# A change to a kernel

A Trainium2 kernel in Tile. Each change is traced through the code before it is run; then its result is given, and at the end why.

## The inputs

From the reference program:

~~~python
D_MODEL = 1024
BATCH = 1
SEQ = 2048
DEPTH = 1
DEC_BATCH = 8
DEC_SEQ = 4
PAST_LEN = 16384
PAGE_SIZE = 128
D_MIX = D_MODEL
D_RWKV = D_MIX // 2
D_POOL = D_MIX - D_RWKV
HEAD_SIZE = 64
N_HEADS = D_RWKV // HEAD_SIZE
D_DECAY_LORA = 64
D_AAA_LORA = 64
POOL_WINDOWS = (2, 4, 8, 16)
N_POOL_GROUPS = len(POOL_WINDOWS)
POOL_GROUP = D_POOL // N_POOL_GROUPS
POOL_BUF = max(POOL_WINDOWS) - 1
D_SHIFT = 3 * D_RWKV + D_DECAY_LORA + D_AAA_LORA
D_IN = D_SHIFT + D_RWKV + 2 * D_POOL
NORM_EPS = 1e-6
GN_EPS = 64e-5
L2_EPS = 1e-12
kernel_name = "hymba_rwkv7_pool_decode_step"
_drawn_inputs = setup_inputs
def setup_inputs(seed: int = 0) -> dict:
    key = jax.random.key(seed)
    ks = jax.random.split(key, 24)
    n = jax.random.normal
    L = DEPTH
    return {
        "x_prompt": n(ks[0], (BATCH, SEQ, D_MODEL), jnp.float32),
        "x_sample": n(ks[1], (DEC_BATCH, DEC_SEQ, D_MODEL), jnp.float32),
        "state_shift": n(ks[2], (L, DEC_BATCH, D_SHIFT), jnp.float32),
        "state_wkv": 0.3 * n(ks[3], (L, DEC_BATCH, N_HEADS, HEAD_SIZE, HEAD_SIZE), jnp.float32),
        "state_pool": n(ks[4], (L, DEC_BATCH, POOL_BUF, D_POOL), jnp.float32),
        "norm_w": 1.0 + 0.05 * n(ks[5], (L, D_MODEL), jnp.float32),
        "w_in": n(ks[6], (L, D_MODEL, D_IN), jnp.float32) * D_MODEL ** -0.5,
        "mu_shift": jax.random.uniform(ks[7], (L, D_SHIFT), jnp.float32),
        "w_decay_b": 0.1 * n(ks[8], (L, D_DECAY_LORA, D_RWKV), jnp.float32) * D_DECAY_LORA ** -0.5,
        "w0": n(ks[9], (L, D_RWKV), jnp.float32),
        "w_aaa_b": 0.5 * n(ks[10], (L, D_AAA_LORA, D_RWKV), jnp.float32) * D_AAA_LORA ** -0.5,
        "a0": 0.1 * n(ks[11], (L, D_RWKV), jnp.float32),
        "k_k": 0.85 + 0.1 * n(ks[12], (L, D_RWKV), jnp.float32),
        "k_a": 1.0 + 0.1 * n(ks[13], (L, D_RWKV), jnp.float32),
        "r_k": 0.1 * n(ks[14], (L, N_HEADS, HEAD_SIZE), jnp.float32),
        "gn_w": 1.0 + 0.05 * n(ks[15], (L, D_RWKV), jnp.float32),
        "gn_b": 0.02 * n(ks[16], (L, D_RWKV), jnp.float32),
        "pool_w": n(ks[17], (L, N_POOL_GROUPS, POOL_GROUP, POOL_GROUP), jnp.float32) * POOL_GROUP ** -0.5,
        "pool_scale": 0.5 + 0.1 * n(ks[18], (L, D_POOL), jnp.float32),
        "w_out": n(ks[19], (L, D_MIX, D_MODEL), jnp.float32) * D_MIX ** -0.5,
        "norm_f": 1.0 + 0.05 * n(ks[20], (D_MODEL,), jnp.float32),
    }
def setup_inputs(seed=0):
    import zlib
    import numpy as np
    out = dict(_drawn_inputs(seed))
    spreads = {}
    factors = {'w_decay_b': 4.87, 'gn_w': 3.021, 'gn_b': 7.329}
    for name, (base, spread) in spreads.items():
        noise = np.random.default_rng([zlib.crc32(name.encode()), seed]).standard_normal(out[name].shape)
        drawn = base * np.exp(spread * noise) if base else spread * noise
        out[name] = __import__('jax').numpy.asarray(drawn.astype(out[name].dtype))
    for name, factor in factors.items():
        out[name] = (out[name] * factor).astype(out[name].dtype)
    return out
~~~

## The kernel

This version passes the check below. Parts that the changes do not touch are left out, as marked.

~~~python
import math
from contextlib import ExitStack
import concourse.bass as bass
import concourse.tile as tile
from concourse import mybir
from concourse.masks import make_identity
from concourse._compat import with_exitstack
F32 = mybir.dt.float32
F32R = mybir.dt.float32r
I32 = mybir.dt.int32
AF = mybir.ActivationFunctionType
ALU = mybir.AluOpType
P = 128
T = 2048
D = 1024
G = 512
NG = T // G
KC = D // P
NPAIR = 4
CH = 64
NCH = G // CH
# ... lines 22 to 28 left out
NS = SB * ST
XB = 12
MU, NW, W0, A0, KK, KA, RK, GW, GB, PSC, NPAR = 0, 13, 21, 25, 29, 33, 37, 41, 45, 49, 53
def rsqrt_newton(nc, pool, out, v, shape, nm, iters=3):
# ... lines 33 to 37 left out
    for _ in range(iters):
# ... lines 39 to 42 left out
def tile_trunk(ctx, tc, xT, xtok, xsT, xstok, par, w_in, wlora, pool_w, w_out, norm_f, st_shift, st_wkv, st_pool,
               y_p, y_s, nsh_p, nwkv_p, npool_p, nsh_s, nwkv_s, npool_s):
    nc = tc.nc
    V, A, PE, GP = nc.vector, nc.scalar, nc.tensor, nc.gpsimd
    mult, add, sub = ALU.mult, ALU.add, ALU.subtract
    cp = ctx.enter_context(tc.tile_pool(name="cp", bufs=1))
    sb = ctx.enter_context(tc.tile_pool(name="sb", bufs=2))
    ps = ctx.enter_context(tc.tile_pool(name="ps", bufs=1, space=bass.MemoryType.PSUM))
    dr = ctx.enter_context(tc.tile_pool(name="dr", bufs=2, space=bass.MemoryType.DRAM))
    do = ctx.enter_context(tc.tile_pool(name="do", bufs=1, space=bass.MemoryType.DRAM))
    def bank(tag, name, bufs, shape=(P, 512)):
        return ps.tile(list(shape), F32, tag=tag, name=name, bufs=bufs)
    ident = cp.tile([P, P], F32, tag="ident", name="ident")
    make_identity(nc, ident)
    ones = cp.tile([P, P], F32, tag="ones", name="ones")
    GP.memset(ones, 1.0)
    bones = cp.tile([P, P], F32, tag="bones", name="bones")
# ... lines 60 to 65 stand in the diff
    dmask = cp.tile([P, 8, 32], F32, tag="dmask", name="dmask")
    GP.memset(dmask, 0.0)
    dm2 = dmask.rearrange("p m t -> p (m t)")
    for q in range(4):
        GP.memset(dm2[32 * q:32 * q + 32, q::36], 1.0)
    cinv = cp.tile([P, 16], F32, tag="cinv", name="cinv")
    for t in range(16):
        GP.memset(cinv[:, t:t + 1], 1.0 / (t + 1))
    pr = cp.tile([P, NPAR], F32, tag="pr", name="pr")
    nc.sync.dma_start(pr, par)
    om = cp.tile([P, 13], F32, tag="om", name="om")
    V.tensor_scalar(out=om, in0=pr[:, MU:MU + 13], scalar1=-1.0, scalar2=1.0, op0=mult, op1=add)
    h0 = cp.tile([P, 8], F32, tag="h0", name="h0")
    V.tensor_scalar(out=h0, in0=pr[:, W0:W0 + 8], scalar1=0.5, scalar2=None, op0=mult)
    nkk = cp.tile([P, 4], F32, tag="nkk", name="nkk")
    V.tensor_scalar(out=nkk, in0=pr[:, KK:KK + 4], scalar1=-0.5, scalar2=None, op0=mult)
    hka = cp.tile([P, 4], F32, tag="hka", name="hka")
    V.tensor_scalar(out=hka, in0=pr[:, KA:KA + 4], scalar1=0.5, scalar2=None, op0=mult)
    oka = cp.tile([P, 4], F32, tag="oka", name="oka")
    V.tensor_scalar(out=oka, in0=pr[:, KA:KA + 4], scalar1=-0.5, scalar2=1.0, op0=mult, op1=add)
    lw = sb.tile([P, 512], F32, tag="t1", name="lw")
    nc.sync.dma_start(lw, wlora[0])
    lwx = sb.tile([P, 512], F32, tag="t1", name="lwx")
    nc.sync.dma_start(lwx, wlora[1])
    lwh = cp.tile([P, 2, 512], F32R, tag="lwh", name="lwh")
    A.activation(lwh[0:64, 0, :], lw[0:64], AF.Copy)
    A.activation(lwh[64:128, 0, :], lwx[64:128], AF.Copy)
    A.activation(lwh[0:64, 1, :], lwx[0:64], AF.Copy)
    A.activation(lwh[64:128, 1, :], lw[64:128], AF.Copy)
    lwl = cp.tile([P, 512], F32R, tag="lwl", name="lwl")
    V.tensor_tensor(out=lwl[0:64], in0=lw[0:64], in1=lwh[0:64, 0, :].bitcast(F32), op=sub)
    V.tensor_tensor(out=lwl[64:128], in0=lw[64:128], in1=lwh[64:128, 1, :].bitcast(F32), op=sub)
    pw = cp.tile([P, 4, P], F32, tag="pw", name="pw")
    nc.sync.dma_start(pw, pool_w)
    carry = cp.tile([P, 13], F32, tag="carry", name="carry")
    V.memset(carry, 0.0)
    pcarry = cp.tile([P, 4, 15], F32, tag="pcarry", name="pcarry")
    V.memset(pcarry, 0.0)
    sst = cp.tile([P, NPAIR, 2, CH], F32, tag="sst", name="sst")
    V.memset(sst[64:128], 0.0)
    lam2 = []
    for i in range(2):
        l = cp.tile([P, NCH, CH + 1], F32, tag=f"lam{i}", name=f"lam{i}")
# ... lines 109 to 111 left out
    spr = cp.tile([P, NM, NS], F32, tag="spr", name="spr")
# ... lines 113 to 115 left out
        V.tensor_tensor(out=sm[:n, :k], in0=ss[:n, :k, 0], in1=ss[:n, :k, 1], op=add)
        V.tensor_scalar(out=sm[:n, :k], in0=sm[:n, :k], scalar1=1.0 / D, scalar2=NORM_EPS, op0=mult, op1=add)
        rsqrt_newton(nc, sb, rs[:n, :k], sm[:n, :k], [n, k], nm)
        return rs
    def sumsq(x, out, nm):
        j = sb.tile([P, 512], mybir.dt.bfloat16, tag="tmp", name=f"junk_{nm}", bufs=3)
        A.activation(j[:x.shape[0]], x, AF.Square, accum_out=out)
    def split_x(kc, x_kc, rb, hi, lo, nm):
        xn = sb.tile([P, 512], F32, tag="xn", name=f"xn_{nm}_{kc}")
        n = x_kc.shape[-1]
        V.scalar_tensor_tensor(out=xn[:, :n], in0=x_kc, scalar=pr[:, NW + kc:NW + kc + 1], in1=rb, op0=mult, op1=mult)
        xv = xn[:, :n]
        if len(hi.shape) == 3:
            xv = xv.rearrange("p (a b) -> p a b", a=2)
        A.activation(hi, xv, AF.Copy)
        V.tensor_tensor(out=lo, in0=xv, in1=hi.bitcast(F32), op=sub)
    def bcast_rows(rs, cols, n, nm):
        rb = bank("mm", f"rb_{nm}", 2)
        for i in range(cols):
            dg = sb.tile([P, P], F32, tag="sn", name=f"dg_{nm}_{i}")
            V.tensor_scalar(out=dg[:n, :n], in0=ident[:n, :n], scalar1=rs[:n, i:i + 1], scalar2=None, op0=mult)
            PE.matmul(rb[:, i * n:(i + 1) * n], ones[:n, :], dg[:n, :n], start=True, stop=True)
        rbs = sb.tile([P, cols * n], F32, tag=f"rbs{cols}", name=f"rbs_{nm}", bufs=1)
        A.activation(rbs, rb[:, :cols * n], AF.Copy)
        return rbs
    def stats(g, ret):
# ... lines 142 to 154 left out
        if g == NG - 1:
            yield
            ret["rbs"] = yield from one(xstok, NS, 1, "s")
            ret["sxr"] = sb.tile([P, KC, NS], F32, tag="sxr", name="sxr", bufs=1)
            nc.sync.dma_start(ret["sxr"], xsT)
    def prep_x(g, st, xs, kcs):
        last = g == NG - 1
        n = G + NS if last else G
        for kc in kcs:
            xr = sb.tile([P, 512], F32, tag="xr", name=f"xr_{g}_{kc}")
            nc.sync.dma_start(xr, xT[kc, :, g * G:(g + 1) * G])
            hi = sb.tile([P, n], F32R, tag="xh", name=f"xh_{g}_{kc}", bufs=XB)
            lo = sb.tile([P, n], F32R, tag="xl", name=f"xl_{g}_{kc}", bufs=XB)
            halves = lambda t: t.rearrange("p (a b) -> p a b", a=2)
            tok = (lambda t: halves(t)[:, :, 0:256]) if last else (lambda t: t)
            split_x(kc, xr, st["rb"], tok(hi), tok(lo), f"g{g}")
            if last:
                split_x(kc, st["sxr"][:, kc, :], st["rbs"], halves(hi)[:, :, 256:272], halves(lo)[:, :, 256:272], "s")
            xs.append((hi, lo))
            yield
    def proj(g, m, xs):
        raw = sb.tile([P, KC, P], F32, tag="wr", name=f"wr_{g}_{m}")
        nc.sync.dma_start(raw, w_in[m])
        hi = sb.tile([P, KC, P], F32R, tag="wh", name=f"wh_{g}_{m}")
        lo = sb.tile([P, KC, P], F32R, tag="wl", name=f"wl_{g}_{m}")
        A.activation(hi, raw, AF.Copy)
        V.tensor_tensor(out=lo, in0=raw, in1=hi.bitcast(F32), op=sub)
        last = g == NG - 1
        segs = []
        w = 272 if last else 512
        for s in range(2 if last else 1):
            pp = bank("pp", f"pp_{g}_{m}_{s}", 2)
            c = slice(s * w, (s + 1) * w)
            for kc in range(KC):
# ... lines 189 to 195 stand in the diff
                A.activation(spr[:, m, 16 * s:16 * s + 16], pp[:, 256:272], AF.Copy)
                segs.append((pp, 256 * s, 256))
            else:
                segs.append((pp, 0, G))
        return segs
    def shift(g, m, segs, tag, bufs=2):
        t1 = sb.tile([P, 512], F32, tag="t1", name=f"t1_{g}_{m}")
        o = sb.tile([P, 512], F32, tag=tag, name=f"{tag}_{g}_{m}", bufs=bufs)
        mu = pr[:, MU + m:MU + m + 1]
        for pp, a, n in segs:
            e = a + n
            A.activation(t1[:, a:e], pp[:, :n], AF.Identity, scale=om[:, m:m + 1])
            V.scalar_tensor_tensor(out=o[:, a + 1:e], in0=pp[:, 0:n - 1], scalar=mu, in1=t1[:, a + 1:e],
                                   op0=mult, op1=add)
            V.scalar_tensor_tensor(out=o[:, a:a + 1], in0=carry[:, m:m + 1], scalar=mu, in1=t1[:, a:a + 1],
                                   op0=mult, op1=add)
            V.tensor_copy(carry[:, m:m + 1], pp[:, n - 1:n])
        return o
    def lora_in(g, pp):
        xs = shift(g, 12, pp, "tmp", 3)
        sw = sb.tile([P, 512], F32R, tag="sw", name=f"sw_{g}", bufs=1)
        sa = sb.tile([P, 512], F32R, tag="sa", name=f"sa_{g}", bufs=1)
        th = sb.tile([P, 512], F32, tag="t1", name=f"lth_{g}")
        A.activation(th[0:64], xs[0:64], AF.Tanh)
        A.activation(sw[0:64], th[0:64], AF.Copy)
        V.tensor_tensor(out=sw[64:128], in0=th[0:64], in1=sw[0:64].bitcast(F32), op=sub)
        A.activation(sa[64:128], xs[64:128], AF.Copy)
        V.tensor_tensor(out=sa[0:64], in0=xs[64:128], in1=sa[64:128].bitcast(F32), op=sub)
        return sw, sa
    def lora_out(g, j, w, st):
        z = bank("mm", f"z_{g}_{j}_{w}", 2)
        c = slice(j * P, (j + 1) * P)
        PE.matmul(z, lwh[:, w, c], st, start=True, stop=False)
        r = slice(64 * w, 64 * w + 64)
        PE.matmul(z, lwl[r, c], st[r], start=False, stop=True)
        t = sb.tile([P, 512], F32, tag=f"th{w}", name=f"th{w}_{g}_{j}", bufs=1)
        A.activation(t, z, AF.Tanh, scale=0.5, bias=h0[:, 4 * w + j:4 * w + j + 1])
        return t
    def gate(g, m, segs, tag):
        t1 = sb.tile([P, 512], F32, tag="t1", name=f"gt_{g}_{m}")
        sg = sb.tile([P, 512], F32, tag=tag, name=f"{tag}_{g}_{m}", bufs=2 if tag == "sg" else 1)
        for pp, a, n in segs:
            A.activation(t1[:, a:a + n], pp[:, :n], AF.Tanh, scale=0.5)
            V.scalar_tensor_tensor(out=sg[:, a:a + n], in0=t1[:, a:a + n], scalar=1.0, in1=pp[:, :n], op0=add, op1=mult)
        return sg
# ... lines 241 to 246 stand in the diff
        for _ in range(n):
            if not q:
                return
            try:
                next(q[0])
            except StopIteration:
                q.pop(0)
    def drain(lane):
# ... lines 255 to 266 stand in the diff
        ths = lora_out(g, j, 0, sw)
        tha = lora_out(g, j, 1, sa)
        V.tensor_scalar(out=ths, in0=ths, scalar1=0.5, scalar2=0.5, op0=mult, op1=add)
        cs = sb.tile([P, 512], F32, tag="cs", name=f"cs_{nm}", bufs=1)
        V.tensor_tensor_scan(out=cs, data0=rmask.rearrange("p c t -> p (c t)"), data1=ths, initial=0.0,
                             op0=mult, op1=add)
        lam = lam2[(g * NPAIR + j) % 2]
        A.activation(lam[:, :, 1:], c3(cs), AF.Exp, scale=-DECAY_C)
        A.activation(cs, cs, AF.Exp, scale=DECAY_C)
        lc = sb.tile([P, 2, NCH], F32, tag="lc", name=f"lc_{nm}", bufs=3)
        for h in range(2):
            A.activation(lc[64:128, h, :], lam[64 * h:64 * h + 64, :, CH], AF.Copy)
        u["lc"] = lc
        k = shift(g, 4 + j, (yield from proj(g, 4 + j, xs)), "kps", 1)
        while alive[0] >= 2:
            for l in ("prod", "solve", "chain"):
# ... lines 283 to 289 stand in the diff
                               in1=lam[:, :, 0:CH], op0=mult, op1=mult)
# ... lines 291 to 302 stand in the diff
        for h in range(2):
            for b in range(2):
                nc.sync.dma_start(dS[b, h:h + 1],
                                    sqs[64 * h:64 * h + 1].rearrange("p (c b t) -> p b c t", b=2, t=32)[:, b])
        r = shift(g, j, (yield from proj(g, j, xs)), "rps", 1)
        V.tensor_tensor(out=AR[:, 1, :, 64:128], in0=c3(r), in1=lam[:, :, 1:], op=mult)
# ... lines 309 to 322 stand in the diff
        if j == NPAIR - 1 and g < NG - 1:
            drain("x")
            lanes["x"].append(prep_x(g + 1, nst, nxs, range(XB - KC, KC)))
        yield from pool_out(g, j, xs, d)
        u["sg"] = gate(g, 13 + j, (yield from proj(g, 13 + j, xs)), "sg")
    def products(g, j, u):
        nm = f"{g}_{j}"
        AR, BK = u["AR"], u["BK"]
        for _ in range(2):
# ... lines 332 to 359 stand in the diff
    def solve(g, j, u):
        nm = f"{g}_{j}"
        HT, dS = u["HT"], u["dS"]
        dA = dr.tile([2, 16, 32, 32], F32, tag="dA", name=f"dA_{nm}")
        TT = HT.rearrange("i h c t -> i (h c) t")
        for b in range(2):
            nc.sync.dma_start(dA[b].rearrange("p i t -> i p t"), TT[32 * b:32 * b + 32, :, 32 * b:32 * b + 32])
        L = sb.tile([P, 32, 32], F32, tag="L", name=f"L_{nm}", bufs=1)
        a2 = sb.tile([P, 32], F32, tag="a2", name=f"a2_{nm}")
        for q in range(4):
            nc.sync.dma_start(a2[32 * q:32 * q + 32], dS.rearrange("b h c t -> (b h c) t"))
            nc.sync.dma_start(L[32 * q:32 * q + 32], dA.rearrange("b p i t -> (b p) i t"))
        for _ in range(3):
            yield
        V.tensor_scalar(out=a2, in0=a2, scalar1=L2_EPS, scalar2=None, op0=add)
        V.reciprocal(a2, a2)
        GP.tensor_tensor(out=L, in0=L, in1=a2.unsqueeze(1).broadcast_to([P, 32, 32]), op=mult)
        X = sb.tile([P, 8, 32], F32, tag="X", name=f"X_{nm}", bufs=1)
        GP.tensor_tensor(out=X, in0=dmask, in1=a2.unsqueeze(1).broadcast_to([P, 8, 32]), op=mult)
        for i in range(31):
            n, w = i // 4 + 1, 31 - i
            tm = sb.tile([P, 80], F32, tag="Xt", name=f"Xt_{nm}_{i}")
            tm = tm[:, :n * w].rearrange("p (n w) -> p n w", w=w)
            GP.tensor_tensor(out=tm, in0=X[:, :n, i:i + 1].broadcast_to([P, n, w]),
                            in1=L[:, i:i + 1, i + 1:].broadcast_to([P, n, w]), op=mult)
            GP.tensor_tensor(out=X[:, :n, i + 1:], in0=X[:, :n, i + 1:], in1=tm, op=add)
            if i % 4 == 3:
                yield
        dX = dr.tile([2, 16, 8, 4, 32], F32, tag="dX", name=f"dX_{nm}")
        for q in range(4):
            nc.sync.dma_start(dX.rearrange("b p m q t -> q (b p) m t")[q], X[32 * q:32 * q + 32])
        GP.memset(TT[32:64, :, 0:32], 0.0)
# ... lines 392 to 398 stand in the diff
        yield
        q1 = bank("mm", f"q1_{nm}", 2, (P, 16, 32))
        for p in range(16):
            PE.matmul(q1[32:64, p, :], TT[0:32, p, 32:64], T11[:, p, :], start=True, stop=True)
        qs = sb.tile([64, 16, 32], F32, tag="tmp", name=f"qs_{nm}", bufs=3)
        A.activation(qs[32:64], q1[32:64], AF.Copy)
        yield
        q2 = bank("mm", f"q2_{nm}", 2, (P, 16, 32))
        for p in range(16):
            PE.matmul(q2[0:32, p, :], qs[32:64, p, :], TT[32:64, p, 32:64], start=True, stop=True)
        A.activation(TT[0:32, :, 32:64], q2[0:32], AF.Copy)
        lanes["chain"].append(pair_chain(g, j, u))
# ... lines 411 to 426 stand in the diff
        for cc in range(NCH):
            c2, c = divmod(cc, 2)
            sv = cur[:, c]
            if cc == NCH - 1:
                dst = sst[64:128, j]
            elif c == 0:
                dst = cur[64:128, 1, :, 0, :]
# ... lines 434 to 440 stand in the diff
            A.activation(pc, ch[0:64, 0], AF.Copy)
            yield
            for h in range(2):
                PE.matmul(ch[64:128, 1, h, :], HT[0:64, h, cc, :], pc[:, h, :], start=True, stop=True)
            A.activation(sv[64:128, :, 1, :], ch[64:128, 1], AF.Copy)
            yield
            for h in range(2):
                PE.matmul(ch[64:128, 2, h, :], BKt[:, h, cc, :], sv[:, h, 1, :], start=True, stop=True)
# ... lines 449 to 458 stand in the diff
        bs = sb.tile([P, 8, 6], F32, tag="bs", name=f"bs_{nm}")
        for i in range(k):
            V.bn_stats(out=bs[:n, i, :], in_=Y[:, i, :])
        st = sb.tile([P, 4, 8], F32, tag="st", name=f"st_{nm}")
        mean, dif, var, rs = (st[:n, i, :k] for i in range(4))
        b = bs[:n, :k]
        V.tensor_tensor(out=mean, in0=b[:, :, 1], in1=b[:, :, 4], op=add)
        V.tensor_tensor(out=dif, in0=b[:, :, 1], in1=b[:, :, 4], op=sub)
        V.tensor_tensor(out=var, in0=b[:, :, 2], in1=b[:, :, 5], op=add)
        V.tensor_tensor(out=dif, in0=dif, in1=dif, op=mult)
        V.scalar_tensor_tensor(out=var, in0=dif, scalar=16.0, in1=var, op0=mult, op1=add)
        V.tensor_scalar(out=var, in0=var, scalar1=1.0 / 64, scalar2=GN_EPS, op0=mult, op1=add)
        V.tensor_scalar(out=mean, in0=mean, scalar1=0.5, scalar2=None, op0=mult)
        rsqrt_newton(nc, sb, rs, var, [n, k], nm)
        V.tensor_tensor(out=yn, in0=Y, in1=mean.unsqueeze(2).broadcast_to([n, k, 64]), op=sub)
        V.tensor_tensor(out=yn, in0=yn, in1=rs.unsqueeze(2).broadcast_to([n, k, 64]), op=mult)
    def pair_back(g, j, u, Y):
        nm = f"{g}_{j}"
        yn = sb.tile([P, 8, 64], F32, tag="tmp", name=f"yn_{nm}", bufs=3)
# ... lines 478 to 484 stand in the diff
        V.scalar_tensor_tensor(out=o1, in0=tr, scalar=pr[:, GW + j:GW + j + 1], in1=u["bv"], op0=mult, op1=add)
        og = sb.tile([P, 512], F32, tag="og", name=f"og_{nm}", bufs=1)
        V.scalar_tensor_tensor(out=og, in0=o1, scalar=pr[:, GB + j:GB + j + 1], in1=u["sg"], op0=add, op1=mult)
        nc.sync.dma_start(o_d[j, :, g * G:(g + 1) * G], og)
        alive[0] -= 1
    def pool_sums(gi, ext, n, mk):
        w = WINS[gi]
        src, lo, width = ext, 0, 1
        while width < w:
            need = 15 - (w - 2 * width)
            m = 15 + n - need
            dst = mk(m)
            a = need - lo
            V.tensor_tensor(out=dst, in0=src[..., a:a + m], in1=src[..., a - width:a - width + m], op=add)
            src, lo, width = dst, need, 2 * width
        return src
    def pool_in(g, i, xs):
        nm = f"{g}_{i}"
        w = WINS[i]
        pp = yield from proj(g, 17 + i, xs)
        ue = sb.tile([P, 15 + G], F32, tag="ue", name=f"ue_{nm}", bufs=1)
        V.tensor_copy(ue[:, 0:15], pcarry[:, i, :])
        for q, a, n in pp:
            A.activation(ue[:, 15 + a:15 + a + n], q[:, :n], AF.Copy)
        V.tensor_copy(pcarry[:, i, :], ue[:, G:])
        cnt = [0]
        def mk(m):
            cnt[0] += 1
            t = sb.tile([P, 15 + G], F32, tag="tmp", name=f"us_{nm}_{cnt[0]}", bufs=3)
# ... lines 514 to 516 left out
        if g == 0:
            V.tensor_scalar(out=tot[:, w - 1:], in0=tot[:, w - 1:], scalar1=1.0 / w, scalar2=None, op0=mult)
            V.tensor_tensor(out=tot[:, :w - 1], in0=tot[:, :w - 1], in1=cinv[:, :w - 1], op=mult)
            V.tensor_tensor(out=d, in0=tot, in1=ue[:, 15:], op=sub)
        else:
            V.scalar_tensor_tensor(out=d, in0=tot, scalar=1.0 / w, in1=ue[:, 15:], op0=mult, op1=sub)
        return d
    def pool_out(g, i, xs, d):
        nm = f"{g}_{i}"
        sg = gate(g, 21 + i, (yield from proj(g, 21 + i, xs)), "th0")
        po = bank("mm", f"po_{nm}", 2)
        PE.matmul(po, pw[:, i, :], d, start=True, stop=True)
        og = sb.tile([P, 512], F32, tag="og", name=f"ogp_{nm}", bufs=1)
        V.scalar_tensor_tensor(out=og, in0=po, scalar=pr[:, PSC + i:PSC + i + 1], in1=sg, op0=mult, op1=mult)
# ... lines 531 to 537 stand in the diff
    slab = {"at": 0, "n": 0}
    def F(shape, nm):
        n = math.prod(shape[1:])
        if slab["at"] + n > slab["n"]:
            t, slab["n"], k = slabs.pop(0)
            slab["t"] = sb.tile([P, slab["n"]], F32, tag=t, name="slab_" + nm, bufs=k)
            slab["at"] = 0
        v = slab["t"][:shape[0], slab["at"]:slab["at"] + n]
        slab["at"] += n
        d = "abcd"[:len(shape) - 1]
        if len(shape) == 2:
            return v
        return v.rearrange(f"p ({' '.join(d)}) -> p {' '.join(d)}", **{x: y for x, y in zip(d, shape[1:])})
    def sample(ret):
# ... lines 552 to 574 left out
        V.tensor_tensor(out=pv, in0=pv, in1=p13, op=sub)
        V.tensor_tensor(out=pv, in0=pv, in1=b32(pr[:, MU:MU + 13], 13), op=mult)
        V.tensor_tensor(out=pv, in0=pv, in1=p13, op=add)
# ... lines 578 to 582 left out
        for w in range(2):
            z = bank("mm", f"s_z{w}", 2)
            rr = slice(64 * w, 64 * w + 64)
            for j in range(4):
                PE.matmul(z[:, j * NS:(j + 1) * NS], lw[rr, j * P:(j + 1) * P], lx[rr], start=True, stop=True)
# ... lines 588 to 594 left out
        ths, tha = th
        V.tensor_scalar(out=ths, in0=ths, scalar1=0.5, scalar2=0.5, op0=mult, op1=add)
# ... lines 597 to 600 left out
        cs = F([P, 4, NS], "s_cs")
        fl = lambda ap: ap.rearrange("p a b -> p (a b)")
        V.tensor_tensor_scan(out=fl(cs), data0=fl(rm), data1=fl(ths), initial=0.0, op0=mult, op1=add)
        lam = F([P, 4, SB, ST + 1], "s_lam")
        V.memset(lam, 1.0)
        A.activation(lam[:, :, :, 1:], seq(cs), AF.Exp, scale=-DECAY_C)
        A.activation(cs, cs, AF.Exp, scale=DECAY_C)
        yield
        lc = F([64, 4, 2, SB], "s_lc")
        for h in range(2):
            A.activation(lc[:, :, h, :], lam[64 * h:64 * h + 64, :, :, ST], AF.Copy)
        yield
        AR = F([P, 4, 2, NS], "s_AR")
        BK = F([P, 4, 2, NS], "s_BK")
        t = F([P, 4, NS], "s_t")
        kk = F([P, 4, NS], "s_kk")
        V.tensor_tensor(out=kk, in0=k, in1=b32(pr[:, KK:KK + 4], 4), op=mult)
        V.tensor_tensor(out=seq(AR[:, :, 0, :]), in0=seq(kk), in1=lam[:, :, :, 0:ST], op=mult)
        V.tensor_tensor(out=seq(AR[:, :, 1, :]), in0=seq(r), in1=lam[:, :, :, 1:], op=mult)
        V.tensor_tensor(out=kk, in0=kk, in1=kk, op=mult)
        V.tensor_tensor(out=cs, in0=k, in1=cs, op=mult)
        V.tensor_tensor(out=t, in0=tha, in1=b32(nkk, 4), op=mult)
        V.tensor_tensor(out=t, in0=t, in1=b32(nkk, 4), op=add)
        V.tensor_tensor(out=BK[:, :, 0, :], in0=cs, in1=t, op=mult)
        V.tensor_tensor(out=t, in0=tha, in1=b32(hka, 4), op=mult)
        V.tensor_tensor(out=t, in0=t, in1=b32(oka, 4), op=add)
        V.tensor_tensor(out=BK[:, :, 1, :], in0=cs, in1=t, op=mult)
        yield
        pd = F([P, 4, NS], "s_pd")
        V.tensor_tensor(out=pd, in0=AR[:, :, 1, :], in1=BK[:, :, 1, :], op=mult)
        V.tensor_tensor(out=pd, in0=pd, in1=b32(pr[:, RK:RK + 4], 4), op=mult)
        bo = bank("mm", "s_bo", 2)
        PE.matmul(bo[:, :4 * NS], bones, fl(pd), start=True, stop=True)
        bv = F([P, 4, NS], "s_bv")
        V.tensor_tensor(out=bv, in0=bo[:, :4 * NS].rearrange("p (j n) -> p j n", n=NS), in1=v, op=mult)
# ... lines 636 to 638 left out
        for h in range(2):
            A.activation(A2[:, :, h], AR[64 * h:64 * h + 64], AF.Copy)
            A.activation(B2[:, :, h], BK[64 * h:64 * h + 64], AF.Copy)
        yield
        dn = bank("mm", "s_dn", 2)
        for j in range(4):
            PE.matmul(dn[0:NS, 2 * j:2 * j + 2], kk[:, j, :], bones[:, 0:128:64], start=True, stop=True)
        dd = F([32, 8], "s_dd")
        V.tensor_scalar(out=dd, in0=dn[0:NS, 0:8], scalar1=L2_EPS, scalar2=None, op0=add)
# ... lines 648 to 650 left out
        for s, nm in ((0, "s_Ab"), (1, "s_Ak")):
            pa = bank("mm", nm + "p", 2, (P, 8, 2, NS))
            for j in range(4):
                for h in range(2):
                    PE.matmul(pa[0:NS, 2 * j + h], B2[:, j, h, s, :], A2[:, j, h].rearrange("p a n -> p (a n)"),
                              start=True, stop=True)
            a = F([32, 8, 2, NS], nm)
            V.tensor_tensor(out=a, in0=pa[0:NS],
                            in1=bm.rearrange("p s b t -> p s (b t)").unsqueeze(1).broadcast_to([32, 8, 2, NS]),
                            op=mult)
            am.append(a)
# ... lines 662 to 673 stand in the diff
        A.activation(bt, tr[0:64], AF.Copy)
        yield
        p1 = bank("mm", "s_p1", 2, (P, 8, SB, 2, ST))
        for hd in range(8):
            s0 = sb.tile([64, SB, 64], F32, tag="SV", name=f"s_s0_{hd}")
            nc.sync.dma_start(s0, st_wkv[:, hd])
            for b in range(SB):
                PE.matmul(p1[0:64, hd, b], s0[:, b, :], A2[:, hd // 2, hd % 2, :, b * ST:(b + 1) * ST],
                          start=True, stop=True)
        yield
        p1s = F([64, 8, 2, SB, ST], "s_p1s")
        for i in range(2):
# ... lines 686 to 692 stand in the diff
        d64 = dd.unsqueeze(2).broadcast_to([32, 8, 64])
        P0 = F([32, 8, 64], "s_P0")
        A.activation(P0, pp[0:NS], AF.Copy)
        sa = F([32, 8, 64], "s_sa")
# ... lines 697 to 709 stand in the diff
            PE.matmul(Y[0:NS, hd, :], Ab[:, hd, 1, :], sa[:, hd, :], start=False, stop=True)
        yield
        bq3 = bq.unsqueeze(2).broadcast_to([32, SB, 64])
        for hd in range(8):
            rh = sb.tile([64, SB, 64], F32, tag="vps", name=f"s_rh_{hd}")
            V.tensor_tensor(out=rh[0:32], in0=sa[:, hd:hd + 1, :].broadcast_to([32, SB, 64]), in1=bq3, op=mult)
            V.tensor_tensor(out=rh[32:64], in0=vt[:, hd:hd + 1, :].broadcast_to([32, SB, 64]), in1=bq3, op=mult)
            un = bank("mm", f"s_un{hd}", 2, (P, SB, 64))
            PE.matmul(un[0:64], bt[:, hd, :], rh, start=True, stop=True)
            s0 = sb.tile([64, SB, 64], F32, tag="SV", name=f"s_s1_{hd}")
            nc.sync.dma_start(s0, st_wkv[:, hd])
            V.tensor_tensor(out=s0, in0=un[0:64], in1=s0, op=add)
            V.tensor_tensor(out=s0, in0=s0, in1=lc[:, hd // 2, hd % 2, :].unsqueeze(2).broadcast_to([64, SB, 64]),
                            op=mult)
            nc.sync.dma_start(nwkv_s[:, hd], s0)
            yield
        yield
# ... lines 727 to 733 stand in the diff
        o4 = og[:, 0:4, :]
        V.tensor_tensor(out=o4, in0=tr[:, :4 * NS].rearrange("p (j n) -> p j n", n=NS), in1=b32(pr[:, GW:GW + 4], 4),
                        op=mult)
        V.tensor_tensor(out=o4, in0=o4, in1=b32(pr[:, GB:GB + 4], 4), op=add)
        V.tensor_tensor(out=o4, in0=o4, in1=bv, op=add)
        yield
        ues = [F([P, 2, SB, 15 + ST], f"s_ue{i}") for i in range(2)]
        pst = F([P, 4, SB, 15], "s_ps")
        nc.sync.dma_start(pst, st_pool)
        for i, ue in enumerate(ues):
            V.tensor_copy(ue[:, :, :, 0:15], pst[:, 2 * i:2 * i + 2])
# ... lines 745 to 747 left out
        po = bank("mm", "s_po", 2)
        for i in range(4):
# ... lines 750 to 756 left out
            V.scalar_tensor_tensor(out=d, in0=tot, scalar=1.0 / WINS[i], in1=ue[:, :, 15:], op0=mult, op1=sub)
            yield
            PE.matmul(po[:, i * NS:(i + 1) * NS], pw[:, i, :], d.rearrange("p b t -> p (b t)"), start=True, stop=True)
        V.tensor_tensor(out=og[:, 4:8, :], in0=po[:, :4 * NS].rearrange("p (j n) -> p j n", n=NS),
                        in1=b32(pr[:, PSC:PSC + 4], 4), op=mult)
        yield
        sg = F([P, 8, NS], "s_sg")
        for o, m in ((0, 13), (4, 21)):
            A.activation(sg[:, o:o + 4, :], spr[:, m:m + 4, :], AF.Tanh, scale=0.5)
            V.scalar_tensor_tensor(out=sg[:, o:o + 4, :], in0=sg[:, o:o + 4, :], scalar=1.0, in1=spr[:, m:m + 4, :],
                                   op0=add, op1=mult)
        V.tensor_tensor(out=og, in0=og, in1=sg, op=mult)
        ret["s"] = og
        yield
# ... lines 771 to 777 stand in the diff
                raw = sb.tile([P, 512], F32, tag="xr", name=f"wo_{c}_{n}")
                nc.sync.dma_start(raw, w_out[c, :, n * 512:(n + 1) * 512])
                if n == 0 or c < XB - 8:
                    hi = sb.tile([P, 512], F32R, tag="xh", name=f"woh_{c}_{n}", bufs=XB)
                    lo = sb.tile([P, 512], F32R, tag="xl", name=f"wol_{c}_{n}", bufs=XB)
                else:
                    hi, lo = spots[2 * (c - XB + 8):2 * (c - XB + 8) + 2]
                A.activation(hi, raw, AF.Copy)
                V.tensor_tensor(out=lo, in0=raw, in1=hi.bitcast(F32), op=sub)
                out[c, n] = (hi, lo)
        return out
    def out_tile(o, res, dst, n, wo, nm):
        hi = sb.tile([P, KC, P], F32R, tag="wh", name=f"oh_{nm}")
        lo = sb.tile([P, KC, P], F32R, tag="wl", name=f"ol_{nm}")
        A.activation(hi[:, :, :n], o, AF.Copy, scale=0.5)
        V.scalar_tensor_tensor(out=lo[:, :, :n], in0=o, scalar=0.5, in1=hi[:, :, :n].bitcast(F32), op0=mult, op1=sub)
        x = sb.tile([P, D], F32, tag="AR", name=f"xo_{nm}")
        nc.sync.dma_start(x[:n], res)
        ss = sb.tile([P, 4, 2], F32, tag="ss", name=f"ss_{nm}")
        for f in range(2):
            pp = bank("pp", f"po_{nm}_{f}", 2)
            for c in range(8):
# ... lines 800 to 806 stand in the diff
            sumsq(x[:n, f * 512:(f + 1) * 512], ss[:n, 0, f:f + 1], f"{nm}_{f}")
        rs = rstd_of(ss, n, 1, nm)
        for f in range(2):
            c = slice(f * 512, (f + 1) * 512)
            V.scalar_tensor_tensor(out=x[:n, c], in0=x[:n, c], scalar=rs[:n, 0:1], in1=nf[f][:n], op0=mult, op1=mult)
        nc.sync.dma_start(dst, x[:n])
    def main():
        st, xs = {}, []
        for _ in stats(0, st):
            pass
        for _ in prep_x(0, st, xs, range(KC)):
            pass
        for g in range(NG):
            nst, nxs = {}, []
            lst = lora_in(g, (yield from proj(g, 12, xs)))
            for j in range(NPAIR):
                if g < NG - 1:
                    if j == 1:
                        lanes["x"].append(stats(g + 1, nst))
                    if j == 3:
                        lanes["x"].append(prep_x(g + 1, nst, nxs, range(XB - KC)))
# ... lines 828 to 830 left out
        drain("prod")
# ... lines 832 to 835 left out
    for f, t in enumerate(("kps", "rps")):
        nf.append(sb.tile([P, 512], F32, tag=t, name=f"nf{f}", bufs=1))
# ... lines 838 to 840 left out
    def outs():
        for i in range(T // P):
            o = sb.tile([P, KC, P], F32, tag="wr", name=f"oi_{i}")
            if i >= T // P - 4:
                drain("solve")
                while alive[0]:
                    step("chain")
# ... lines 848 to 855 left out
    def tail():
        drain("solve")
# ... lines 858 to 864 left out
def kernel(x_prompt, x_sample, state_shift, state_wkv, state_pool, norm_w, w_in, mu_shift, w_decay_b, w0, w_aaa_b, a0,
# ... lines 866 to 876 left out
    ins = {
        "xT": c(xp.T).reshape(KC, P, T),
        "xtok": c(xp),
        "xsT": c(xs.reshape(NS, KC, P).transpose(2, 1, 0)),
        "xstok": c(xs),
        "par": par,
        "w_in": c(a(w_in)[0].reshape(KC, P, NM, P).transpose(2, 1, 0, 3)),
# ... lines 884 to 896 left out
    args = [nc.dram_tensor("in_" + n, v.shape, mybir.dt.from_np(v.dtype), kind="ExternalInput").ap()
            for n, v in ins.items()]
# ... lines 899 to 901 left out
    r = run_bass_kernel_spmd(nc, [{"in_" + n: v for n, v in ins.items()}], core_ids=[0]).results[0]
# ... lines 903 to 913 left out
~~~

## The check

Each version is built for the chip and then run in the instruction-level simulator with its race detector on. The run must end, and the outputs must be finite and agree with the reference within bounds. A version can fail by a data race, a semaphore race, a deadlock, NaN or inf, wrong values, a read of memory that it has not written, or a refusal by the build. The simulator fills memory that was never written with NaN and refuses most reads of bytes that still belong to an earlier tile. Tile gives a tile its slot at its first write; tiles of one tag take their slots in the order in which the code first writes them, while other ready work may be reordered; a deadlock over slots is found when the kernel is built.

## Change 1, to the kernel above

~~~diff
--- before.py
+++ after.py
@@ -60,6 +60,8 @@
     GP.memset(bones, 0.0)
     for h in range(2):
         GP.memset(bones[64 * h:64 * h + 64, 64 * h:64 * h + 64], 1.0)
+    bonr = cp.tile([P, P], F32R, tag="bonr", name="bonr")
+    A.activation(bonr, bones, AF.Copy)
     rmask = cp.tile([P, NCH, CH], F32, tag="rmask", name="rmask")
     GP.memset(rmask, 1.0)
     GP.memset(rmask[:, :, 0:1], 0.0)
@@ -189,7 +191,7 @@
                 xh, xl = xs[kc]
                 PE.matmul(pp[:, :w], hi[:, kc, :], xh[:, c], start=(kc == 0), stop=False)
                 PE.matmul(pp[:, :w], hi[:, kc, :], xl[:, c], start=False, stop=False)
-                PE.matmul(pp[:, :w], lo[:, kc, :], xh[:, c], start=False, stop=(kc == KC - 1))
+                mark[0] = PE.matmul(pp[:, :w], lo[:, kc, :], xh[:, c], start=False, stop=(kc == KC - 1))
                 if kc % (4 if last else 2) == (3 if last else 1):
                     yield
             if last:
@@ -241,6 +243,7 @@
     def c3(ap):
         return ap.rearrange("p (c t) -> p c t", t=CH)
     alive = [0]
+    mark = [None]
     lanes = {"prod": [], "solve": [], "chain": [], "x": [], "tail": []}
     def step(lane, n=1):
         q = lanes[lane]
@@ -255,12 +258,22 @@
         while lanes[lane]:
             step(lane)
     def run(gen):
-        for i, _ in enumerate(gen):
-            step("prod")
-            step("solve")
-            step("chain", 2)
+        for _ in gen:
+            with tc.issue_after(mark[0].ins):
+                step("prod")
+                step("solve")
+                step("chain", 2)
             step("x")
             step("tail")
+    def head_sums(x, nm):
+        hi = sb.tile([P, 512], F32R, tag="tmp", name=f"h_{nm}", bufs=3)
+        A.activation(hi, x, AF.Copy)
+        lo = sb.tile([P, 512], F32R, tag="hl", name=f"l_{nm}", bufs=1)
+        V.tensor_tensor(out=lo, in0=x, in1=hi.bitcast(F32), op=sub)
+        s = bank("mm", nm, 2)
+        PE.matmul(s, bonr, hi, start=True, stop=False)
+        PE.matmul(s, bonr, lo, start=False, stop=True)
+        return s
     def pair_front(g, j, xs, nxs, lst, nst, u):
         nm = f"{g}_{j}"
         sw, sa = lst
@@ -283,7 +296,7 @@
                 step(l)
         alive[0] += 1
         AR = sb.tile([P, 2, NCH, P], F32, tag="AR", name=f"AR_{nm}")
-        BK = sb.tile([P, 2, NCH, P], F32, tag="BK", name=f"BK_{nm}", bufs=1)
+        BK = sb.tile([P, NCH, P], F32, tag="BK", name=f"BK_{nm}", bufs=1)
         kk2 = sb.tile([P, 512], F32, tag="tmp", name=f"kk2_{nm}", bufs=3)
         A.activation(kk2, k, AF.Square, scale=pr[:, KK + j:KK + j + 1])
         V.scalar_tensor_tensor(out=AR[:, 1, :, 0:64], in0=c3(k), scalar=pr[:, KK + j:KK + j + 1],
@@ -291,12 +304,10 @@
         V.tensor_tensor(out=cs, in0=k, in1=cs, op=mult)
         ab = sb.tile([P, 512], F32, tag="tmp", name=f"ab_{nm}", bufs=3)
         A.activation(ab, tha, AF.Identity, scale=nkk[:, j:j + 1], bias=nkk[:, j:j + 1])
-        V.tensor_tensor(out=BK[:, 1, :, 64:128], in0=c3(cs), in1=c3(ab), op=mult)
+        V.tensor_tensor(out=BK[:, :, 64:128], in0=c3(cs), in1=c3(ab), op=mult)
         A.activation(tha, tha, AF.Identity, scale=hka[:, j:j + 1], bias=oka[:, j:j + 1])
-        V.tensor_tensor(out=BK[:, 1, :, 0:64], in0=c3(cs), in1=c3(tha), op=mult)
-        nc.sync.dma_start(BK[64:128, 0], BK[0:64, 1])
-        sq = bank("mm", f"sq_{nm}", 2)
-        PE.matmul(sq, bones, kk2, start=True, stop=True)
+        V.tensor_tensor(out=BK[:, :, 0:64], in0=c3(cs), in1=c3(tha), op=mult)
+        sq = head_sums(kk2, f"sq_{nm}")
         sqs = sb.tile([P, 512], F32, tag="tmp", name=f"sqs_{nm}", bufs=3)
         A.activation(sqs, sq, AF.Copy)
         dS = dr.tile([2, 2, NCH, 32], F32, tag="dS", name=f"dS_{nm}")
@@ -309,14 +320,13 @@
         nc.sync.dma_start(AR[64:128, 0], AR[0:64, 1])
         prod = sb.tile([P, 512], F32, tag="tmp", name=f"prod_{nm}", bufs=3)
         V.scalar_tensor_tensor(out=c3(prod), in0=AR[:, 1, :, 64:128], scalar=pr[:, RK + j:RK + j + 1],
-                               in1=BK[:, 1, :, 0:64], op0=mult, op1=mult)
+                               in1=BK[:, :, 0:64], op0=mult, op1=mult)
         u.update(AR=AR, BK=BK, dS=dS)
         lanes["prod"].append(products(g, j, u))
         d = yield from pool_in(g, j, xs)
         v = shift(g, 8 + j, (yield from proj(g, 8 + j, xs)), "vps", 2)
         u["v"] = v
-        bo = bank("mm", f"bo_{nm}", 2)
-        PE.matmul(bo, bones, prod, start=True, stop=True)
+        bo = head_sums(prod, f"bo_{nm}")
         bv = sb.tile([P, 512], F32, tag="bv", name=f"bv_{nm}")
         V.tensor_tensor(out=bv, in0=bo, in1=v, op=mult)
         u["bv"] = bv
@@ -332,28 +342,28 @@
             yield
         HT = sb.tile([P, 2, NCH, 64], F32, tag="HT", name=f"HT_{nm}")
         BKt = sb.tile([P, 2, NCH, 64], F32, tag="BKt", name=f"BKt_{nm}")
-        for c2 in range(NCH // 2):
-            pa = bank("pa", f"pa_{nm}_{c2}", 1, (P, 2, 2, P))
+        for b in range(2):
+            cr = slice(4 * b, 4 * b + 4)
             for h in range(2):
-                for c in range(2):
-                    cc = 2 * c2 + c
-                    PE.matmul(pa[:, h, c, :], BK[64:128, h, cc, :], AR[64:128, h, cc, :], start=True, stop=True)
-            cr = slice(2 * c2, 2 * c2 + 2)
-            A.activation(HT[0:64, :, cr, :], pa[64:128, :, :, 0:64], AF.Copy)
-            A.activation(HT[64:128, :, cr, :], pa[64:128, :, :, 64:128], AF.Copy)
-            A.activation(AR[0:64, :, cr, :], pa[0:64], AF.Copy)
-            yield
+                pa = bank("pt", f"pa_{nm}_{b}_{h}", 2, (P, 4, P))
+                hr = slice(64 * h, 64 * h + 64)
+                for c in range(4):
+                    PE.matmul(pa[:, c, :], BK[hr, 4 * b + c, :], AR[hr, 1, 4 * b + c, :], start=True, stop=True)
+                A.activation(HT[0:64, h, cr, :], pa[64:128, :, 0:64], AF.Copy)
+                A.activation(HT[64:128, h, cr, :], pa[64:128, :, 64:128], AF.Copy)
+                A.activation(AR[0:64, h, cr, :], pa[0:64], AF.Copy)
+                yield
         v = AR[0:64].rearrange("p h c (s t) -> p (h c) s t", s=2)
         GP.affine_select(out=v, in_=v, pattern=[[0, 2 * NCH], [1, 2], [1, 64]], compare_op=ALU.is_ge, fill=0.0,
                          base=-1, channel_multiplier=-1)
         v = HT[64:128].rearrange("p h c t -> p (h c) t")
         GP.affine_select(out=v, in_=v, pattern=[[0, 2 * NCH], [1, 64]], compare_op=ALU.is_ge, fill=0.0,
                          base=0, channel_multiplier=-1)
-        for h in range(2):
-            tr = bank("tr", f"trb_{nm}_{h}", 1, (P, NCH, 64))
-            for c in range(NCH):
-                PE.transpose(tr[:, c, :], BK[64:128, h, c, :], ident[64:128, 64:128])
-            A.activation(BKt[:, h], tr, AF.Copy)
+        for b in range(2):
+            tr = bank("pt", f"trb_{nm}_{b}", 2, (P, 4, 2, 64))
+            for c in range(4):
+                PE.transpose(tr[:, c].rearrange("p h k -> p (h k)"), BK[:, 4 * b + c, :], ident)
+            A.activation(BKt[:, :, 4 * b:4 * b + 4, :].rearrange("p h c k -> p c h k"), tr, AF.Copy)
             yield
         u.update(HT=HT, BKt=BKt)
         lanes["solve"].append(solve(g, j, u))
@@ -392,7 +402,7 @@
         for b in range(2):
             nc.sync.dma_start(TT[32 * b:32 * b + 32, :, 32 * b:32 * b + 32],
                                 dX[b].rearrange("p m q t -> (m q) p t"))
-        for _ in range(3):
+        for _ in range(20):
             yield
         T11 = sb.tile([32, 16, 32], F32, tag="tmp", name=f"T11_{nm}", bufs=3)
         V.transpose(T11, TT[0:32, :, 0:32])
@@ -411,16 +421,13 @@
     def pair_chain(g, j, u):
         nm = f"{g}_{j}"
         AR, HT, BKt, lc, v = u["AR"], u["HT"], u["BKt"], u["lc"], u["v"]
-        Y = bank("py", f"Y_{nm}", 1, (P, NCH // 2, 2, 64))
+        Y = sb.tile([P, NCH // 2, 2, 64], F32, tag="yt", name=f"Y_{nm}", bufs=1)
         def stacks(c2):
             s = sb.tile([P, 2, 2, 2, 64], F32, tag="SV", name=f"SV_{nm}_{c2}")
-            tr = bank("tr", f"trv_{nm}_{c2}", 1, (P, 4, 64))
+            tr = bank("pt", f"trv_{nm}_{c2}", 2, (P, 2, 64))
+            PE.transpose(tr.rearrange("p h v -> p (h v)"), v[:, c2 * P:(c2 + 1) * P], ident)
             for c in range(2):
-                cc = 2 * c2 + c
-                PE.transpose(tr[0:64, 2 * c:2 * c + 2].rearrange("p h v -> p (h v)"),
-                             v[:, cc * CH:(cc + 1) * CH], ident)
-            A.activation(s[0:64].rearrange("p c h s v -> p (c h) s v"),
-                         tr[0:64].unsqueeze(2).broadcast_to([64, 4, 2, 64]), AF.Copy)
+                A.activation(s[0:64, c], tr[64 * c:64 * c + 64].unsqueeze(2).broadcast_to([64, 2, 2, 64]), AF.Copy)
             return s
         cur = stacks(0)
         A.activation(cur[64:128, 0, :, 0, :], sst[64:128, j], AF.Copy)
@@ -434,7 +441,7 @@
             else:
                 cur = stacks(c2 + 1)
                 dst = cur[64:128, 0, :, 0, :]
-            ch = bank("ch", f"ch_{nm}_{cc}", 1, (P, 4, 2, 64))
+            ch = bank("ch", f"ch_{nm}_{cc}", 2, (P, 4, 2, 64))
             for h in range(2):
                 PE.matmul(ch[0:64, 0, h, :], AR[:, h, cc, 0:64], sv[:, h, 0, :], start=True, stop=True)
             pc = sb.tile([64, 2, 64], F32, tag="pc", name=f"pc_{nm}_{cc}")
@@ -449,10 +456,10 @@
             sn = sb.tile([P, 2, 64], F32, tag="sn", name=f"sn_{nm}_{cc}")[64:128]
             V.tensor_tensor(out=sn, in0=ch[64:128, 2], in1=sv[64:128, :, 0, :], op=add)
             V.tensor_tensor(out=dst, in0=sn, in1=lc[64:128, :, cc:cc + 1].broadcast_to([64, 2, 64]), op=mult)
-            yo = slice(64 * c, 64 * c + 64)
             for h in range(2):
-                PE.matmul(Y[yo, c2, h, :], AR[:, h, cc, 64:128], sv[:, h, 0, :], start=True, stop=False)
-                PE.matmul(Y[yo, c2, h, :], HT[64:128, h, cc, :], sv[64:128, h, 1, :], start=False, stop=True)
+                PE.matmul(ch[64:128, 0, h, :], AR[:, h, cc, 64:128], sv[:, h, 0, :], start=True, stop=False)
+                PE.matmul(ch[64:128, 0, h, :], HT[64:128, h, cc, :], sv[64:128, h, 1, :], start=False, stop=True)
+            A.activation(Y[64 * c:64 * c + 64, c2], ch[64:128, 0], AF.Copy)
             yield
         yield from pair_back(g, j, u, Y)
     def group_norm(Y, yn, n, k, nm):
@@ -478,7 +485,7 @@
         group_norm(Y.rearrange("p a h v -> p (a h) v"), yn, P, 8, nm)
         for _ in range(3):
             yield
-        tr = bank("tr", f"try_{nm}", 1)
+        tr = bank("pt", f"try_{nm}", 2)
         for i in range(4):
             PE.transpose(tr[:, i * P:(i + 1) * P], yn[:, 2 * i:2 * i + 2, :].rearrange("p h v -> p (h v)"), ident)
         o1 = sb.tile([P, 512], F32, tag="o1", name=f"o1_{nm}", bufs=1)
@@ -531,7 +538,7 @@
         nc.sync.dma_start(o_d[4 + i, :, g * G:(g + 1) * G], og)
     def b32(ap, k):
         return ap.unsqueeze(2).broadcast_to([P, k, NS])
-    slabs = [("BKt", 1024, 2), ("BKt", 1024, 2), ("HT", 1024, 2)]
+    slabs = [("BKt", 1024, 2), ("HT", 1024, 2), ("yt", 512, 1)]
     slabs += [(t, 512, b) for t, b in (("xn", 2), ("xn", 2), ("t1", 2), ("t1", 2), ("sw", 1), ("sa", 1), ("th0", 1),
                                        ("th1", 1), ("cs", 1), ("rbs4", 1), ("bv", 2), ("bv", 2), ("sg", 2), ("sg", 2),
                                        ("o1", 1), ("og", 1))]
@@ -662,12 +669,12 @@
         Ab, Ak = am
         yield
         vt = F([32, 8, 64], "s_vt")
-        tr = bank("tr", "s_trv", 1)
+        tr = bank("pt", "s_trv", 2)
         for j in range(4):
             PE.transpose(tr[0:NS, j * P:(j + 1) * P], v[:, j, :], ident)
         A.activation(vt.rearrange("p h v -> p (h v)"), tr[0:NS], AF.Copy)
         bt = F([64, 8, 64], "s_bt")
-        tr = bank("tr", "s_trb", 1, (P, 8, 64))
+        tr = bank("pt", "s_trb", 2, (P, 8, 64))
         for j in range(4):
             for h in range(2):
                 PE.transpose(tr[0:64, 2 * j + h, :], B2[:, j, h].rearrange("p a n -> p (a n)"), ident[0:64, 0:64])
@@ -686,7 +693,7 @@
             A.activation(p1s[:, :, i], p1[0:64, :, :, i, :], AF.Copy)
         p1m = p1s.rearrange("p h a b t -> p h a (b t)")
         yield
-        pp = bank("pa", "s_pp", 1, (P, 8, 64))
+        pp = bank("pt", "s_pp", 2, (P, 8, 64))
         for hd in range(8):
             PE.matmul(pp[0:NS, hd, :], p1m[:, hd, 0, :], ident[0:64, 0:64], start=True, stop=False)
             PE.matmul(pp[0:NS, hd, :], Ak[:, hd, 0, :], vt[:, hd, :], start=False, stop=True)
@@ -697,13 +704,13 @@
         V.tensor_tensor(out=sa, in0=P0, in1=d64, op=mult)
         for it in range(ST - 1):
             yield
-            x = bank("ch", f"s_it{it}", 1, (P, 8, 64))
+            x = bank("ch", f"s_it{it}", 2, (P, 8, 64))
             for hd in range(8):
                 PE.matmul(x[0:NS, hd, :], Ab[:, hd, 0, :], sa[:, hd, :], start=True, stop=True)
             V.tensor_tensor(out=sa, in0=x[0:NS], in1=P0, op=add)
             V.tensor_tensor(out=sa, in0=sa, in1=d64, op=mult)
         yield
-        Y = bank("py", "s_Y", 1, (P, 8, 64))
+        Y = bank("ch", "s_Y", 2, (P, 8, 64))
         for hd in range(8):
             PE.matmul(Y[0:NS, hd, :], p1m[:, hd, 1, :], ident[0:64, 0:64], start=True, stop=False)
             PE.matmul(Y[0:NS, hd, :], Ak[:, hd, 1, :], vt[:, hd, :], start=False, stop=False)
@@ -727,7 +734,7 @@
         og = F([P, 8, NS], "s_og")
         yn = F([32, 8, 64], "s_yn")
         group_norm(Y[0:NS], yn, NS, 8, "s")
-        tr = bank("tr", "s_try", 1)
+        tr = bank("pt", "s_try", 2)
         for j in range(4):
             PE.transpose(tr[:, j * NS:(j + 1) * NS], yn[:, 2 * j:2 * j + 2, :].rearrange("p h v -> p (h v)"),
                          ident[0:NS, 0:NS])
@@ -771,7 +778,7 @@
     def load_wout():
         out = {}
         spare = [sb.tile([P, n, 512], F32R, tag=t, name="wo1_" + t, bufs=b)
-                 for t, n, b in (("BK", 4, 1), ("L", 2, 1), ("HT", 2, 2))]
+                 for t, n, b in (("BK", 2, 1), ("L", 2, 1), ("HT", 2, 2), ("BKt", 2, 2))]
         spots = [t[:, i, :] for t in spare for i in range(t.shape[1])]
         for n in range(2):
             for c in range(8):
@@ -800,7 +807,7 @@
                 wh, wl = wo[c, f]
                 PE.matmul(pp[:n], hi[:, c, :n], wh, start=(c == 0), stop=False)
                 PE.matmul(pp[:n], hi[:, c, :n], wl, start=False, stop=False)
-                PE.matmul(pp[:n], lo[:, c, :n], wh, start=False, stop=(c == 7))
+                mark[0] = PE.matmul(pp[:n], lo[:, c, :n], wh, start=False, stop=(c == 7))
                 if c % 2:
                     yield
             V.tensor_tensor(out=x[:n, f * 512:(f + 1) * 512], in0=pp[:n], in1=x[:n, f * 512:(f + 1) * 512], op=add)
~~~

### Trace

1. The hunks, in order.
- New `bonr`, F32R [128,128] in `cp`, copied from `bones` by ScalarE.
- `proj` and `out_tile`: `mark[0]` holds the last matmul of each kc; `run` wraps the prod/solve/chain steps in `tc.issue_after(mark[0].ins)`.
- `head_sums`: hi in tag "tmp" (3 slots), lo in new tag "hl" (1 slot), two F32R matmuls into an "mm" bank.
- `BK` becomes [P, NCH, P]; the copy `BK[64:128, 0] <- BK[0:64, 1]` is removed; `sq` and `bo` come from `head_sums`.
- `products`: `pa` in tag "pt" (2 banks), per (b, h), operands `BK[hr]`, `AR[hr, 1]`; transposes take all 128 partitions.
- `solve`: 3 yields become 20.
- `pair_chain`: `Y` moves to SBUF tag "yt" (1 slot); `stacks` does one transpose; "ch" gets 2 banks; the output matmuls go to `ch[64:128, 0]`.
- "tr", "pa", "py" become "pt" or "ch" in `pair_back` and `sample`; `slabs` and `spare` lists change.

2. PSUM total. Printed tags: pp 2, mm 2, pt 2, ch 2. `pa` is 4·128·4 = 2048 B, `ch` is 4·2·64·4 = 2048 B. That is 8 of 8 banks, as before (2+2+1+1+1+1). SBUF: `BK` drops 4096 B; `bonr` 512 + "hl" 2048 + "yt" 4·2·64·4 = 2048 add 4608 B; net +512 B. The total cannot be formed.

3. `mark[0]`: is it None at first use? `main` runs `stats` and `prep_x` with `pass`, so its first yield is inside `proj`, after kc = 1, when `mark[0]` is set. The added edges point from lane instructions to a matmul traced earlier, the same direction as the code order.

4. `products`, order of reads and writes of `AR`. Before, h = 1 read `AR[64:128, 1]` and h = 0 read `AR[64:128, 0]`, the DMA copy of `AR[0:64, 1]`. Now h = 0 reads `AR[0:64, 1, 4b+c]` directly. The evacuation writes `AR[0:64, h, cr]`. Does it clobber an input?
- b=0, h=0: reads `AR[0:64,1,0..3]`, writes `AR[0:64,0,0:4]`.
- b=0, h=1: reads `AR[64:128,1,0..3]`, writes `AR[0:64,1,0:4]`, already consumed.
- b=1, h=0: reads `AR[0:64,1,4..7]`, still original; b=1, h=1 then overwrites it.
`prod` reads `AR[:, 1, :, 64:128]` before `products` is appended, and the DMA `AR[64:128, 0] <- AR[0:64, 1]` stays for the chain; both come earlier in the code and Tile orders the overwrite after them. Values match the old ones. lhsT and rhs both start at partition 64h, and each row tile has its own `pa` tile.

5. `BKt`. The transpose of `BK[:, 4b+c, :]` gives out[col, p], p = (h, k), stored as `tr[col, c, h, k]`. The copy targets `BKt` rearranged "p c h k", so `BKt[col, h, 4b+c, k]`, the old layout. Both column halves of `BK` are written on all 128 partitions by the two `tensor_tensor` lines.

6. `stacks(c2)`. `v[:, c2*128:(c2+1)*128]` holds chunks 2c2 and 2c2+1; the transpose puts token t on partition t, so `tr[64c:64c+64]` is chunk 2c2+c with columns (h, v). It is broadcast over s into `s[0:64, c]`. The ScalarE copy from partitions 64:128 to 0:64 is the kind used for `HT[0:64]`.

7. `ch[64:128, 0]`: free region? `ch[0:64, 0]`, `ch[64:128, 1]`, `ch[64:128, 2]` are the other uses; the new region is disjoint. For h=0: start, accumulate; then h=1's start clears bits on quadrants 2-3 after h=0 has closed, and bits are not data. The earlier groups are single matmuls. `Y[64c:64c+64, c2]` over cc = 0..7 covers all of `Y` before `group_norm`. `pair_back` runs inside the same generator, so the next chain writes the single "yt" slot only after those reads are traced.

8. "tmp" with 3 slots, the main suspicion. First writes in `pair_front`: kk2 (A), ab (B), h_sq (C), sqs. No yield lies among them in the printed lines. `ab` has been read by the `BK` line, so sqs finds a slot. Then `prod` takes one and is now still read only after `pool_in` and `proj(8+j)`, as before. During that time `pool_sums` needs two (src and dst, no yield inside). So no lane may hold a "tmp" tile across a yield at that point. Holders across a yield: `T11` and `qs` in `solve`, `yn` in `pair_back` (3 yields). `yn` is written at chain step 24 of its generator and read at step 27; with 2 chain steps per yield of `run` it is live for about two yields. If that falls on `pool_in`'s `pool_sums` with w ≥ 4, prod + yn + src hold 3 slots and dst waits for `yn`'s transposes, traced later on TensorE and tied behind a later `mark` matmul.

9. Counting yields to place these. A `proj` yields 4 times. Pair j: k 4, r 4, then products is appended at time 0; pool_in proj 1-4, `pool_sums` after 4, v 5-8, `head_sums(prod)` after 8, pool gate 9-12, sg 13-16, next k 17-20, r 21-24: a period of 24. `products` yields 2+4+2 = 8 times and ends at step 9, appending `solve`. `solve` yields 3, then at i = 3,7,...,27 (7), then 20: steps 9..38. Step 39 writes `T11`, yield; 40 writes `qs`, yield; 41 finishes. However `while alive[0] >= 2` at time 44 (pair j+2 after its k) steps the lanes until pair j ends. The chain starts at 41; times 41-44 give 8 steps; the rest, including `yn`, runs inside the while loop, where `pair_front` holds no "tmp" tile. Meanwhile solve j+1 is stepped there too: it started at 41 and needs 33 steps; the loop takes about 20 trips of one chain step, putting it near step 24; its `T11` then lands about 7-9 yields later: r proj 4 yields, pool_in proj 4 yields, so near `pool_sums` of pair j+2.

10. Exact count. Chain needs 24 + 3 yields + 1 finishing call = 28 calls; 8 done by 44; 20 trips. Solve j+1 starts at 42 (step 41 popped solve j): calls at 42,43,44 = 3, plus 20 = 23. Then 8 yields give call 31 at the last yield before `pool_sums`. Call 31 passes the 30 yields and writes `T11`, then yields. So `T11` is live, read by q1 at call 32, when `pool_sums` of pair 2 (w = 8, three tiles) is traced: prod, T11, us_1 fill the slots; us_2 needs one while us_1 is its source. `T11` frees only after the q1 matmuls, which carry an edge to the `mark` matmul of `proj(8+j)`, kc = 1. That matmul needs `lo` from VectorE, traced after us_2, but ready work may be reordered, and it does not depend on us_2. q1 needs an "mm" bank; earlier "mm" tiles are read. So the wait resolves; `qs` is written after the us tiles. Lines 392-398 are partly printed, so the count may be off by one.

11. `spare`: 2+2+2+2 = 8 spots; with XB = 12, c = 4..7 uses spots 0..7. The BK tile 2·512·4 = 4096 B fits. `slabs` loses 512 elements and now claims "yt"; the total demand of `F` and the ordering of `tail` are in omitted lines.

12. `head_sums` precision: hi plus lo against exact ones, written by ScalarE and VectorE as F32R like the other splits.

13. Weighing. No certain fault appears. The riskiest access is the in-place `AR[0:64, 1]` read in `products`, closed by the h=0-before-h=1 order. The residual risk is a slot deadlock on "tmp" or "yt", or the shortened `slabs` list. The forecast is a pass.

Verdict before the run: it passes the check (chance of passing: 62 in 100).

### Result

The version passed the check.

## Why change 1 passed

A near version failed with a data race:

~~~text
PsumBankConflict: PSUM bank conflict (core 0): PE WRITE(pa_0_0_0_466) and the earlier PE WRITE(pa_0_0_0_466) both use PSUM bank 4, partitions 0-31, and nothing orders them: the earlier instruction is PE instruction #106 and engine PE is only synchronized with PE instructions through #80. PSUM collision: two Tensor Engine matmuls from different row tiles (stationary operands at SBUF partitions 0 and 64, tiling mode 64x128) write the same PSUM bank quadrant (partitions 0-127 and 0-127) without ordering. The PE array runs different row tiles of one tiling mode concurrently; on trn2 this is NRT error 1004 (PSUM_COLLISION) at 4 or more fp32 columns per matmul and silently wrong sums at 1-2 column [cut]
~~~

From that version to this one (the hunks that bear on the fault; 7 others are left out):

~~~diff
--- before.py
+++ after.py
@@ -343,16 +343,15 @@
         HT = sb.tile([P, 2, NCH, 64], F32, tag="HT", name=f"HT_{nm}")
         BKt = sb.tile([P, 2, NCH, 64], F32, tag="BKt", name=f"BKt_{nm}")
-        for c2 in range(NCH // 2):
-            pa = bank("pa", f"pa_{nm}_{c2}", 1, (P, 2, 2, P))
+        for b in range(2):
+            cr = slice(4 * b, 4 * b + 4)
             for h in range(2):
+                pa = bank("pt", f"pa_{nm}_{b}_{h}", 2, (P, 4, P))
                 hr = slice(64 * h, 64 * h + 64)
-                for c in range(2):
-                    cc = 2 * c2 + c
-                    PE.matmul(pa[:, h, c, :], BK[hr, cc, :], AR[hr, 1, cc, :], start=True, stop=True)
-            cr = slice(2 * c2, 2 * c2 + 2)
-            A.activation(HT[0:64, :, cr, :], pa[64:128, :, :, 0:64], AF.Copy)
-            A.activation(HT[64:128, :, cr, :], pa[64:128, :, :, 64:128], AF.Copy)
-            A.activation(AR[0:64, :, cr, :], pa[0:64], AF.Copy)
-            yield
+                for c in range(4):
+                    PE.matmul(pa[:, c, :], BK[hr, 4 * b + c, :], AR[hr, 1, 4 * b + c, :], start=True, stop=True)
+                A.activation(HT[0:64, h, cr, :], pa[64:128, :, 0:64], AF.Copy)
+                A.activation(HT[64:128, h, cr, :], pa[64:128, :, 64:128], AF.Copy)
+                A.activation(AR[0:64, h, cr, :], pa[0:64], AF.Copy)
+                yield
         v = AR[0:64].rearrange("p h c (s t) -> p (h c) s t", s=2)
         GP.affine_select(out=v, in_=v, pattern=[[0, 2 * NCH], [1, 2], [1, 64]], compare_op=ALU.is_ge, fill=0.0,
~~~

The change removes `dma_start(BK[64:128, 0], BK[0:64, 1])` and reads `BK[hr, ...]`, `AR[hr, 1, ...]`. Head 0 now runs on the row tile at partition 0 and head 1 on the row tile at 64. The Trainium skill's page "PSUM — Partial Sum Buffer" states that different row tiles must not write one bank at once, and the message agrees.

In the near version `pa = bank("pa", ..., 1, (P, 2, 2, P))` stood outside `for h in range(2)`. Both heads wrote `pa[:, h, c, :]` of one tile, which matches the message: two writes to `pa_0_0_0_466`, stationary operands at partitions 0 and 64, bank 4. The original kernel also shared the tile, but both heads read `BK[64:128, h, cc, :]`, a single row tile.

Here `pa = bank("pt", f"pa_{nm}_{b}_{h}", 2, (P, 4, P))` is inside the `h` loop, so one tile holds four chunks of one head, 4·128·4 = 2048 B. A bank is reused only after its ScalarE evacuations.

A second such pair is new: the `HT[0:64, h, cc, :]` and `HT[64:128, h, cc, :]` matmuls both write `ch[64:128]`. The second reads `sv[64:128, h, 1, :]`, which ScalarE copies from the first's output, so they are ordered. On the chip: not run.

The trace in hindsight. The forecast was right. Step 4 decided it in one clause, "each row tile has its own `pa` tile"; step 13 ranked another access first. Step 7 missed the two `HT` row tiles in `ch[64:128]`.

False steps:
- Step 8, `yn` "written at chain step 24 ... read at step 27": 24 yields come first, so calls 25 and 28.
- Step 8, "no lane may hold a "tmp" tile across a yield at that point": too strong, since step 10 finds `T11` held there with a wait that resolves.
- Step 9, the next solve "started at 41": 42, as step 10 corrected.
- Step 10, "partly printed": those lines, through `V.transpose(T11, ...)`, all stand in the diff; call 31 is exact.

Steps 9 and 10 rested on left-out parts of `main` and `pool_in`; step 11 left `F` and `tail` open. The result settles the "tmp" and "yt" slot doubts and the `slabs` doubt for this build.

To carry over. When a change moves matmul operands to a new start partition, for example by dropping a copy that kept both heads at partition 64, list each matmul's row tile against the PSUM tile it writes.
